# A change to a kernel

A Trainium2 kernel in Tile. Each change is traced through the code before it is run; then its result is given, and at the end why.

## The inputs

From the reference program:

~~~python
D_MODEL = 1024
BATCH = 1
SEQ = 128
DEPTH = 2
DEC_BATCH = 1
DEC_SEQ = 512
PAST_LEN = 128
GRID_W = 64
N_MIXERS = 2
N_SSM_LAYERS = (DEPTH + 1) // 2
N_ATTN_LAYERS = DEPTH // 2
SSM_GROUP = 16
SSM_GROUPS = D_MODEL // SSM_GROUP
SSM_STATE = 64
DT_MIN = 1e-3
DT_MAX = 1e-1
HEAD_DIM = 64
N_HEADS = D_MODEL // HEAD_DIM
N_KV_HEADS = 4
KV_REP = N_HEADS // N_KV_HEADS
WINDOW = 128
ATTN_BLOCK = 128
ROPE_BASE = 10000.0
ROPE_AXIS_DIM = HEAD_DIM // 2
QKV_DIM = (N_HEADS + 2 * N_KV_HEADS) * HEAD_DIM
PEER_HEADS = 8
PEER_NKEYS = 128
PEER_EXPERTS = PEER_NKEYS * PEER_NKEYS
PEER_TOPK = 16
PEER_KEY_DIM = 256
PEER_HALF = PEER_KEY_DIM // 2
PEER_CHUNK = 128
DN_ALPHA = (2 * DEPTH) ** 0.25
DN_BETA = (8 * DEPTH) ** -0.25
LN_EPS = 1e-5
NEG_INF = -1e30
kernel_name = 'hybrid_s5_swa_peer_diffusion_step'
~~~

The reference program's inputs, by name, type and shape:

~~~text
x_prompt: float32 [1, 128, 1024]
x_sample: float32 [1, 512, 1024]
state_ssm_re: float32 [1, 1, 2, 64, 64]
state_ssm_im: float32 [1, 1, 2, 64, 64]
cache_k: float32 [1, 1, 128, 4, 64]
cache_v: float32 [1, 1, 128, 4, 64]
c: float32 [1, 1024]
c_ctx: float32 [1024]
w_mod: float32 [2, 1024, 6144]
b_mod: float32 [2, 6144]
ln_g: float32 [2, 2, 1024]
ln_b: float32 [2, 2, 1024]
ssm_w_in: float32 [1, 1024, 1024]
ssm_a_re: float32 [1, 2, 64, 64]
ssm_a_im: float32 [1, 2, 64, 64]
ssm_log_dt: float32 [1, 2, 64]
ssm_b_re: float32 [1, 2, 64, 64, 16]
ssm_b_im: float32 [1, 2, 64, 64, 16]
ssm_c_re: float32 [1, 2, 64, 16, 64]
ssm_c_im: float32 [1, 2, 64, 16, 64]
ssm_d: float32 [1, 1024]
ssm_w_glu: float32 [1, 1024, 2048]
ssm_w_out: float32 [1, 1024, 1024]
attn_w_qkv: float32 [1, 1024, 1536]
attn_sink: float32 [1, 16]
attn_w_out: float32 [1, 1024, 1024]
peer_w_q: float32 [2, 1024, 2048]
peer_keys: float32 [2, 2, 8, 128, 128]
peer_u: float32 [2, 16384, 1024]
peer_v: float32 [2, 16384, 1024]
~~~

## The kernel

This version passes the check below. Parts that the changes do not touch are left out, as marked.

~~~python
import math
from contextlib import ExitStack
import concourse.bass as bass
import concourse.tile as tile
from concourse import mybir
from concourse.masks import make_identity
F32 = mybir.dt.float32
F16 = mybir.dt.float16
BF16 = mybir.dt.bfloat16
I32 = mybir.dt.int32
U32 = mybir.dt.uint32
AF = mybir.ActivationFunctionType
ALU = mybir.AluOpType
AX = mybir.AxisListType
PSUM = bass.MemoryType.PSUM
DRAM = bass.MemoryType.DRAM
P = 128
D = 1024
KT = D // P
NS = 512
NP = 128
NT = NS + NP
SEGS = ((0, NS), (NS, NT))
TC = 8
NCS = NS // TC
NCP = NP // TC
NCH = NCS + NCP
NG = 64
ALPHA = 4.0 ** 0.25
EPS = 1e-5 / (ALPHA * ALPHA)
SA = 16.0
SW = 64.0
ISC = 1.0 / (SA * SW)
SG = 64.0
IVG = 1.0 / (SG * SW)
NK = 128
TOPK = 16
NH = 8
TG = 32
UB = 6
OG = 16
NTT = NT // P
def rev(ap, dim):
    dims = [list(d) for d in ap.ap]
    st, n = dims[dim]
    dims[dim] = [-st, n]
    return bass.AP(tensor=ap.tensor, offset=ap.offset + st * (n - 1), ap=dims)
class Kern:
    def __init__(self, tc, ins, outs, dbg=None):
        self.tc = tc
        self.nc = tc.nc
        self.i = ins
        self.o = outs
        self.dbg = dbg or {}
    def dump(self, name, ap):
        if name in self.dbg:
            self.nc.sync.dma_start(self.dbg[name], ap)
    def setup(self, ctx):
        nc, tc = self.nc, self.tc
        self.cp = ctx.enter_context(tc.tile_pool(name="cp", bufs=1))
        self.dp = ctx.enter_context(tc.tile_pool(name="dp", bufs=1, space=DRAM))
        self.psA = ctx.enter_context(tc.tile_pool(name="psA", bufs=2, space=PSUM))
        self.psB = ctx.enter_context(tc.tile_pool(name="psB", bufs=2, space=PSUM))
        self.psC = ctx.enter_context(tc.tile_pool(name="psC", bufs=2, space=PSUM))
        cp = self.cp
        self.x = cp.tile([P, KT, NT], F32, name="x")
        self.ident = cp.tile([P, P], F32, name="ident")
        make_identity(nc, self.ident)
        self.ident16 = cp.tile([P, P], F16, name="ident16")
        nc.vector.tensor_copy(self.ident16, self.ident)
        self.ones = cp.tile([P, P], F32, name="ones")
        nc.vector.memset(self.ones, 1.0 / D)
        self.epst = cp.tile([P, 1], F32, name="epst")
        nc.vector.memset(self.epst, EPS)
        self.csil = cp.tile([P, KT, 2], F32, name="csil")
        self.mods = [cp.tile([P, 6, KT, 2], F32, name=f"mods{l}") for l in range(2)]
        self.bmod = cp.tile([P, 2, 48], F32, name="bmod")
        self.lng = cp.tile([P, 2, 2, KT], F32, name="lng")
        self.lnb = cp.tile([P, 2, 2, KT], F32, name="lnb")
        ct = cp.tile([P, KT, 2], F32, name="ct")
# ... lines 81 to 85 left out
        self.iota16 = cp.tile([P, TOPK], F16, name="iota16")
        nc.sync.dma_start(self.iota16, self.i["iota16"])
    def behind(self, ins, after):
        if after is not None:
            self.tc.add_manual_dep(ins.ins, after.ins.name, mybir.DependencyInfo(
                mybir.DependencyClass.Sync, mybir.DependencyReason.DATA), reason="pace")
    def modulation(self, l, js, wp, ring=("wm", 3)):
        nc = self.nc
        for j in js:
            ps = self.psA.tile([P, 1024], F32, tag="lin", name="mod")
            for kt in range(KT):
                w = wp.tile([P, D], F32, tag=ring[0], bufs=ring[1], name="wmod")
                nc.sync.dma_start(w, self.i["w_mod"][l, kt * P:(kt + 1) * P, j * D:(j + 1) * D])
                for n in range(2):
                    nc.tensor.matmul(ps[0:2, n * 512:(n + 1) * 512], self.csil[:, kt, :], w[:, n * 512:(n + 1) * 512],
                                     start=kt == 0, stop=kt == KT - 1)
            row = wp.tile([2, D], F32, tag=ring[0], bufs=ring[1], name="mrow")
            nc.scalar.activation(row, ps[0:2, :], AF.Copy)
            pt = self.psC.tile([P, 512], F32, tag="c", name="modt")
            for dt in range(KT):
                nc.tensor.matmul(pt[:, dt * 2:dt * 2 + 2], row[:, dt * P:(dt + 1) * P], self.ident[0:2, 0:2],
                                 start=True, stop=True)
            m = self.mods[l][:, j]
            nc.vector.tensor_tensor(m, pt[:, 0:16].rearrange("p (k c) -> p k c", c=2),
# ... lines 110 to 116 left out
    def make_h(self, l, j, hh, hl, wp, keep=None, hb=2):
        nc = self.nc
        m = self.mods[l]
        for kt in range(KT):
            h32 = wp.tile([P, NT], F32, tag="h32", bufs=hb, name="h32")
            for c, (a, b) in enumerate(SEGS):
                nc.vector.tensor_scalar(h32[:, a:b], self.x[:, kt, a:b], m[:, j + 1, kt, c:c + 1],
                                        m[:, j, kt, c:c + 1], ALU.mult, ALU.add)
            nc.scalar.activation(hh[:, kt, :], h32, AF.Copy)
            nc.vector.tensor_tensor(hl[:, kt, :], h32, hh[:, kt, :], ALU.subtract)
            if keep is not None:
                keep(kt, h32)
    def lin(self, w, mts, hh, hl, evac, wp, split=None, ring=None):
        nc = self.nc
        for mt in mts:
            rp, tag, bufs = ring or (wp, "w32", 2)
            w32 = rp.tile([P, KT, P], F32, tag=tag, bufs=bufs, name="w32")
            nc.sync.dma_start(w32, w[mt])
            wh = wp.tile([P, KT, P], F16, tag="wh", bufs=2, name="wh")
            wl = wp.tile([P, KT, P], F16, tag="wl", bufs=2, name="wl")
            (split or self.split)(wh, wl, w32, SW)
            ps = self.psA.tile([P, 1024], F32, tag="lin", name="lin")
            for kt in range(KT):
                for n, (ww, h) in enumerate(((wh, hh), (wh, hl), (wl, hh))):
                    for a, b in SEGS:
                        nc.tensor.matmul(ps[:, a:b], ww[:, kt, :], h[:, kt, a:b],
                                         start=kt == 0 and n == 0, stop=kt == KT - 1 and n == 2)
            evac(mt, ps)
    def gate_add(self, l, j):
        nc = self.nc
        def f(mt, ps):
            for c, (a, b) in enumerate(SEGS):
                nc.vector.scalar_tensor_tensor(
                    self.x[:, mt, a:b], ps[:, a:b], self.mods[l][:, j, mt, c:c + 1], self.x[:, mt, a:b],
                    ALU.mult, ALU.add)
        return f
    def layer_norm(self, l, n):
        with self.tc.tile_pool(name="lnp", bufs=1) as wp:
            self._layer_norm(l, n, wp)
    def _layer_norm(self, l, n, wp):
        nc = self.nc
        x = self.x
        ps = self.psA.tile([P, 1024], F32, tag="lin", name="lnm")
        for kt in range(KT):
            for a, b in SEGS:
                nc.tensor.matmul(ps[:, a:b], self.ones, x[:, kt, a:b], start=kt == 0, stop=kt == KT - 1)
        mu = wp.tile([P, NT], F32, tag="mu", bufs=1, name="mu")
        nc.scalar.activation(mu, ps[:, 0:NT], AF.Copy)
        pv = self.psA.tile([P, 1024], F32, tag="lin", name="lnv")
        for kt in range(KT):
            nc.vector.tensor_tensor(x[:, kt, :], x[:, kt, :], mu, ALU.subtract)
            sq = wp.tile([P, NT], F32, tag="sq", bufs=2, name="sq")
            nc.scalar.activation(sq, x[:, kt, :], AF.Square)
            for a, b in SEGS:
                nc.tensor.matmul(pv[:, a:b], self.ones, sq[:, a:b], start=kt == 0, stop=kt == KT - 1)
        ve = wp.tile([P, NT], F32, tag="ve", bufs=1, name="ve")
        nc.vector.tensor_scalar(ve, pv[:, 0:NT], EPS, None, ALU.add)
        sd = wp.tile([P, NT], F32, tag="sd", bufs=1, name="sd")
        nc.scalar.activation(sd, ve, AF.Sqrt)
        rs = wp.tile([P, NT], F32, tag="mu", bufs=1, name="rs")
        nc.vector.reciprocal(rs, sd)
        t = wp.tile([P, NT], F32, tag="sq", bufs=2, name="nt")
# ... lines 179 to 186 left out
    def exp_f32(self, out, x, wp, shape):
        nc = self.nc
        v = nc.vector
        t = lambda n, dt=F32: wp.tile(shape, dt, tag=f"ex{n}", bufs=1, name=f"ex{n}")
        k, r, q, ki = t("k"), t("r"), t("q"), t("i", I32)
        magic = 12582912.0
        v.tensor_scalar(k, x, 1.4426950408889634, magic, ALU.mult, ALU.add)
        v.tensor_scalar(k, k, magic, None, ALU.subtract)
        v.tensor_scalar(k, k, -126.0, 127.0, ALU.max, ALU.min)
        v.scalar_tensor_tensor(r, k, -0.693359375, x, ALU.mult, ALU.add)
# ... lines 197 to 203 left out
    def sincos(self, s, c, th, wp, shape):
        nc = self.nc
        v = nc.vector
        t = lambda n: wp.tile(shape, F32, tag=f"ex{n}", bufs=1, name=f"sc{n}")
        k, r, m = t("k"), t("r"), t("q")
        magic = 12582912.0
        v.tensor_scalar(k, th, 1.0 / (2 * math.pi), magic, ALU.mult, ALU.add)
        v.tensor_scalar(k, k, magic, None, ALU.subtract)
        v.scalar_tensor_tensor(r, k, -6.28125, th, ALU.mult, ALU.add)
        v.scalar_tensor_tensor(r, k, -1.93500518798828125e-3, r, ALU.mult, ALU.add)
# ... lines 214 to 222 left out
    def cmul(self, eng, outr, outi, ar, ai, br, bi, t1, t2):
        eng.tensor_tensor(t1, ai, bi, ALU.mult)
        eng.tensor_tensor(t2, ai, br, ALU.mult)
        eng.tensor_tensor(outr, ar, br, ALU.mult)
        eng.tensor_tensor(outi, ar, bi, ALU.mult)
        eng.tensor_tensor(outr, outr, t1, ALU.subtract)
        eng.tensor_tensor(outi, outi, t2, ALU.add)
    def s5(self, l):
        nc, tc = self.nc, self.tc
        v = nc.vector
        GC = 8
        NC8 = NG // GC
        H = P // 2
        SB = 1024.0
        SU = SA * ISC
        dKK = self.dp.tile([NG, 32, 2, 15 * 16], F16, name="dKK")
        dCA = self.dp.tile([NC8, 4, P, 8 * P], F16, name="dCA")
        dU = self.dp.tile([D, TC, 2, NCH], F16, name="dU")
        dY = self.dp.tile([D, TC, NCH], F32, name="dY")
        outer = ExitStack()
        op = outer.enter_context(tc.tile_pool(name="s5o", bufs=1))
        wp = outer.enter_context(tc.tile_pool(name="s5w", bufs=1))
        wst = ExitStack()
        W = wst.enter_context(tc.tile_pool(name="s5W", bufs=1, side="right")).tile([P, NG, 2, 2, P], F16, name="W")
        A8r = op.tile([P, 2, NG], F32, name="A8r")
        A8i = op.tile([P, 2, NG], F32, name="A8i")
        h0 = op.tile([P, 2, NG], F32, name="h0")
        kst = ExitStack()
        kp = kst.enter_context(tc.tile_pool(name="s5k", bufs=1, side="right"))
        inner = ExitStack()
        ip = inner.enter_context(tc.tile_pool(name="s5i", bufs=1))
        sh = [P, NG]
        ld = lambda name, shape: self._load(ip, name, shape)
        are, aim, ldt = ld("a_re", sh), ld("a_im", sh), ld("log_dt", sh)
        self.modulation(l, (1, 0), wp)
        NB = NG * 16 + 16
        Braw = [ip.tile([P, NB], F32, tag=f"braw{k}", name=f"braw{k}") for k in range(2)]
        for k, n in enumerate(("b_re", "b_im")):
            nc.scalar.dma_start(Braw[k][:, :NG * 16].rearrange("p (g c) -> p g c", c=16), self.i[n])
        Cre, Cim = (kp.tile([P, NG, 16], F32, name=f"c{k}") for k in range(2))
        nc.scalar.dma_start(Cre, self.i["c_re"])
        nc.scalar.dma_start(Cim, self.i["c_im"])
        Bre, Bim = (t[:, :NG * 16].rearrange("p (g c) -> p g c", c=16) for t in Braw)
        nc.scalar.dma_start(self.x, self.i["xT"])
        dmat = kp.tile([P, 16, 16], F32, name="dmat")
        nc.scalar.dma_start(dmat, self.i["dmat"])
        nc.scalar.dma_start(h0, self.i["h0"])
        pt = lambda n, s=sh: ip.tile(s, F32, name=n)
        dt, tr, ti, mag, sn, cs = (pt(n) for n in ("dt", "tr", "ti", "mag", "sn", "cs"))
        self.exp_f32(dt, ldt, ip, sh)
        v.tensor_tensor(tr, are, dt, ALU.mult)
        v.tensor_tensor(ti, aim, dt, ALU.mult)
        self.exp_f32(mag, tr, ip, sh)
        self.sincos(sn, cs, ti, ip, sh)
        Pr, Pi = pt("Pr", [P, 9, NG]), pt("Pi", [P, 9, NG])
        q1, q2 = (ip.tile([P, 512], F32, tag=f"u{k}", name=f"q{k}")[:, :4 * NG].rearrange("p (e g) -> p e g", g=NG)
# ... lines 279 to 289 left out
        PCr, PCi = kp.tile([P, NG, 10], F32, name="PCr"), kp.tile([P, NG, 10], F32, name="PCi")
        for src, b, c, sg in ((Pr, PBr, PCr, 1.0), (Pi, PBi, PCi, -1.0)):
            v.memset(c[:H, :, 9:10], 0.0)
            v.memset(c[H:, :, 0:1], 0.0)
            s3 = src.rearrange("p e g -> p g e")
            nc.scalar.activation(c[:H, :, 0:9], s3[:H], AF.Copy, scale=sg)
            nc.scalar.activation(rev(c[H:, :, 1:10], 2), s3[H:], AF.Copy, scale=sg)
            nc.scalar.activation(rev(b[:H], 2), s3[:H, :, 0:8], AF.Copy)
            nc.scalar.activation(b[H:], s3[H:, :, 0:8], AF.Copy)
        nc.scalar.activation(Cre, Cre, AF.Copy, scale=SW)
        nc.scalar.activation(Cim, Cim, AF.Copy, scale=-SW)
        nc.scalar.activation(dmat, dmat, AF.Copy, scale=SW)
        am, cr, ci, den = pt("am"), pt("cr"), pt("ci"), pt("den")
        v.tensor_scalar(am, Pr[:, 1], 1.0, None, ALU.subtract)
        v.tensor_tensor(den, are, are, ALU.mult)
        v.tensor_tensor(q1[:, 0], aim, aim, ALU.mult)
# ... lines 306 to 309 left out
        v.tensor_tensor(cr, cr, q1[:, 0], ALU.add)
        v.scalar_tensor_tensor(cr, cr, SB, den, ALU.mult, ALU.mult)
        v.tensor_tensor(ci, Pi[:, 1], are, ALU.mult)
        v.tensor_tensor(q2[:, 0], am, aim, ALU.mult)
        v.tensor_tensor(ci, ci, q2[:, 0], ALU.subtract)
        v.scalar_tensor_tensor(ci, ci, SB, den, ALU.mult, ALU.mult)
        for k in range(2):
            v.tensor_copy(A8r[:, k], Pr[:, 8])
# ... lines 318 to 321 left out
        U = self.x.rearrange("p k t -> p (k t)").bitcast(F16).rearrange("p (g h n) -> p g h n", h=2, n=NCH)
        def evac_u(mt, ps):
            us = wp.tile([P, TC, 2, NCH], F16, tag="us", bufs=1, name="us")
            for (a, b), (c, d) in zip(SEGS, ((0, NCS), (NCS, NCH))):
                src = ps[:, a:b].rearrange("p (n s) -> p s n", s=TC)
                nc.scalar.activation(us[:, :, 0, c:d], src, AF.Copy, scale=SU)
                v.scalar_tensor_tensor(us[:, :, 1, c:d], src, SU, us[:, :, 0, c:d], ALU.mult, ALU.subtract)
            nc.scalar.dma_start(dU[mt * P:(mt + 1) * P], us)
            if mt % 4 == 3:
                src = dU[(mt - 3) * P:(mt + 1) * P].rearrange("(g c) s h n -> s c g (h n)", c=16)
                for s in range(TC):
                    nc.sync.dma_start(U[s * 16:(s + 1) * 16, (mt - 3) * 8:(mt + 1) * 8].rearrange("p g h n -> p g (h n)"),
                                      src[s])
        bb = lambda k: (Bre, Bim)[k]
        for gs in (slice(0, 32), slice(32, 64)):
            t1, t2 = (ip.tile([P, 32, 16], F32, tag=f"u{k}", name=f"t{k}") for k in (1, 2))
            bc = lambda a: a[:, gs, None].to_broadcast([P, 32, 16])
            self.cmul(v, Bre[:, gs], Bim[:, gs], bc(cr), bc(ci), Bre[:, gs], Bim[:, gs], t1, t2)
        Bh, Bl = (kp.tile([P, 2, NB], F16, name=f"Bb{k}") for k in "hl")
        for k in range(2):
            v.memset(Braw[k][:, NG * 16:], 0.0)
            nc.scalar.activation(Bh[:, k], Braw[k], AF.Copy)
            v.tensor_tensor(Bl[:, k], Braw[k], Bh[:, k], ALU.subtract)
        G4 = 4
        def state_weights(k):
            gs = slice(k * G4, (k + 1) * G4)
            AB = ip.tile([P, G4, 2, 8, 16], F32, tag="AB", bufs=2, name="AB")
            u1 = ip.tile([P, G4, 8, 16], F32, tag="u1", name="u1")
            u2 = ip.tile([P, G4, 8, 16], F32, tag="u2", name="u2")
            e4 = lambda a: a[:, gs, :, None].to_broadcast([P, G4, 8, 16])
            b4 = lambda a: a[:, gs, None, :].to_broadcast([P, G4, 8, 16])
            self.cmul(v, AB[:, :, 0], AB[:, :, 1], e4(PBr), e4(PBi), b4(bb(0)), b4(bb(1)), u1, u2)
            ABs = ip.tile([P, 2, G4, 2, P], F16, tag="ABs", bufs=2, name="ABs")
            fl = AB.rearrange("p g r s c -> p g r (s c)")
            nc.scalar.activation(ABs[:, 0], fl, AF.Copy)
            v.tensor_tensor(ABs[:, 1], fl, ABs[:, 0], ALU.subtract)
            for j in range(G4):
                pt_ = self.psB.tile([P, 512], F32, tag="b", name="wt")
                for r in range(2):
                    for n in range(2):
                        mm = nc.tensor.matmul(pt_[:, (2 * r + n) * P:(2 * r + n + 1) * P], ABs[:, n, j, r],
                                              self.ident16, start=True, stop=True)
                ev = nc.scalar.activation(W[:, k * G4 + j].rearrange("p r h m -> p (r h m)"), pt_, AF.Copy)
            return mm, ev
        KKt = {}
        late = []
        def store(dst, src):
            late.append((dst, src))
            if len(late) > 2:
                nc.scalar.dma_start(*late.pop(0))
        def carry(k, g2):
            g0 = k * G4 + 2 * g2
            gs = slice(g0, g0 + 2)
            CA = kp.tile([P, 2, 2, 10, 16], F32, tag="CA", bufs=3, name="CA")
            u1 = kp.tile([P, 2, 10, 16], F32, tag="v1", name="v1")
            u2 = kp.tile([P, 2, 10, 16], F32, tag="v2", name="v2")
            e4 = lambda a: a[:, gs, :, None].to_broadcast([P, 2, 10, 16])
            b4 = lambda a: a[:, gs, None, :].to_broadcast([P, 2, 10, 16])
            self.cmul(nc.gpsimd, CA[:, 0], CA[:, 1], e4(PCr), e4(PCi), b4(Cre), b4(Cim), u1, u2)
            return CA
        def kernels(k, g2, CA, mm, ev):
            if g2 == 0:
                KKt[1] = [self.psC.tile([P, 512], F32, tag="c", name=n) for n in ("kf", "kb")]
            pf, pb = KKt[1]
            g0 = k * G4 + 2 * g2
            CAs = kp.tile([P, 2, 2, 2, 10, 16], F16, tag="CAs", bufs=3, name="CAs")
            self.behind(nc.scalar.activation(CAs[:, 0], CA, AF.Copy), ev)
            nc.gpsimd.tensor_tensor(CAs[:, 1], CA, CAs[:, 0], ALU.subtract)
            store(dCA[g0 // GC, (g0 % GC) // 2].rearrange("p (z m) -> p z m", m=P),
                  CAs.rearrange("p n r j e c -> p (n r j) (e c)")[:, :, 16:144])
            for j in range(2):
                g, q = g0 + j, 2 * g2 + j
                for d, pp in ((0, pf), (1, pb)):
                    rows = slice(d * H, (d + 1) * H)
                    for r in range(2):
                        for n, (bt, cn) in enumerate(((Bh, 0), (Bl, 0), (Bh, 1))):
                            i = nc.tensor.matmul(pp[32 * q:32 * q + 32, :P], bt[rows, r, g * 16:g * 16 + 32],
                                             CAs[rows, cn, r, j, 2 * d:2 * d + 8].rearrange("p e c -> p (e c)"),
                                             start=r == 0 and n == 0, stop=r == 1 and n == 2,
                                             skip_group_check=True, tile_position=(d * H, 32 * q))
                            self.behind(i, mm)
                            mm = None
            if g2 == 0:
                return
            KK = kp.tile([P, 16, 16], F32, tag="KK", bufs=2, name="KK")
            pf3 = pf[:, :P].rearrange("p (e c) -> p e c", c=16)
            pb3 = pb[:, :P].rearrange("p (e c) -> p e c", c=16)
            nc.scalar.activation(KK[:, 7:15], pf3, AF.Copy, scale=1.0 / SB)
            nc.scalar.activation(KK[:, 0:7], pb3[:, 0:7], AF.Copy, scale=1.0 / SB)
            nc.scalar.activation(KK[:, 15], pb3[:, 7], AF.Copy, scale=1.0 / SB)
            nc.gpsimd.tensor_tensor(KK[:, 7], KK[:, 7], KK[:, 15], ALU.add)
            nc.gpsimd.tensor_tensor(KK[:, 7], KK[:, 7], dmat[:, k], ALU.add)
            if k % 2 == 0:
                KKt[0] = kp.tile([P, 2, 2, 240], F16, tag="KKs", bufs=2, name="KKs")
            KKs = KKt[0]
            kf = KK[:, 0:15].rearrange("p e c -> p (e c)")
            nc.scalar.activation(KKs[:, k % 2, 0], kf, AF.Copy)
            nc.gpsimd.tensor_tensor(KKs[:, k % 2, 1], kf, KKs[:, k % 2, 0], ALU.subtract)
            if k % 2:
                store(dKK[(k - 1) * 4:(k + 1) * 4].rearrange("(a q) c h k -> (q c) a (h k)", q=4),
                      KKs.rearrange("p a h k -> p a (h k)"))
        pend = []
        for k in range(NG // G4):
            mm, ev = state_weights(k)
            if k == 1:
                self.make_h(l, 0, hh, hl, ip, hb=1)
            if 2 <= k < 2 + KT:
                self.lin(self.i["ssm_w_in"], (k - 2,), hh, hl, evac_u, wp)
            for g2 in range(2):
                pend.append((k, g2, carry(k, g2)))
            while pend and 3 * (2 * pend[0][0] + pend[0][1]) <= 4 * k:
                kernels(*pend.pop(0), mm, ev)
        inner.close()
        st = ExitStack()
        sp = st.enter_context(tc.tile_pool(name="s5s", bufs=1))
        Rs = sp.tile([P, NCS, 2, NG], F32, name="Rs")
        Rp = sp.tile([P, NCP, 2, NG], F32, name="Rp")
        P3 = ((0, 0), (0, 1), (1, 0))
        SR = 1.0 / (SB * SA)
        for g0 in range(0, NG, 3):
            n = min(3, NG - g0)
            ps = self.psB.tile([P, 512], F32, tag="b", name="sin")
            for j in range(n):
                for r in range(2):
                    for m, (a, b) in enumerate(P3):
                        mm = nc.tensor.matmul(ps[:, (2 * j + r) * NCH:(2 * j + r + 1) * NCH], W[:, g0 + j, r, a],
                                         U[:, g0 + j, b], start=m == 0, stop=m == 2)
            pv = ps[:, :2 * n * NCH].rearrange("p (g r c) -> p c r g", r=2, c=NCH)
            nc.scalar.activation(Rs[:H, :, :, g0:g0 + n], pv[:H, :NCS], AF.Copy, scale=SR)
            v.tensor_scalar(rev(Rs[H:, :, :, g0:g0 + n], 1), pv[H:, :NCS], SR, None, ALU.mult)
            ev = nc.scalar.activation(Rp[:H, :, :, g0:g0 + n], pv[:H, NCS:], AF.Copy, scale=SR)
            v.tensor_scalar(rev(Rp[H:, :, :, g0:g0 + n], 1), pv[H:, NCS:], SR, None, ALU.mult)
        for z in pend:
# ... lines 455 to 457 left out
        def step(R, i, prev):
            a = sp.tile([P, 2, NG], F32, tag="ra", bufs=3, name="ra")
            b = sp.tile([P, 2, NG], F32, tag="rb", bufs=3, name="rb")
            v.tensor_tensor(a, prev, A8r, ALU.mult)
            v.tensor_tensor(b, rev(prev, 1), A8i, ALU.mult)
            v.tensor_tensor(a, a, R[:, i], ALU.add)
            v.tensor_tensor(R[:, i], a, b, ALU.add)
# ... lines 465 to 471 left out
        yp = yst.enter_context(tc.tile_pool(name="s5y", bufs=1, side="right"))
        y2 = ExitStack()
        yq = y2.enter_context(tc.tile_pool(name="s5q", bufs=1, side="right"))
        Wf = W.rearrange("p g r h m -> p (g r h m)")
        M = Wf[:, :NG * 2 * P].rearrange("p (g n m) -> p g n m", n=2, m=P)
        CAb = Wf[:, NG * 2 * P:NG * 3 * P].rearrange("p (b q n r j m) -> p b q n r j m", b=2, q=4, n=2, r=2, j=2)
        for gs in (slice(0, NG // 2), slice(NG // 2, NG)):
            mk = dKK[gs, :16].rearrange("g c h k -> c g h k")
            for s in range(TC):
                for n in range(2):
                    nc.gpsimd.dma_start(M[s * 16:(s + 1) * 16, gs, n], mk[:, :, n, (7 - s) * 16:(7 - s) * 16 + P])
        Hsb = Wf[:, NG * 3 * P:NG * 3 * P + 8 * GC * NCH].rearrange("p (b n r g c) -> p b n r g c", b=2, n=2, r=2, g=GC)
        yh = yp.tile([P, KT, NT], F16, name="yh")
        yl = yp.tile([P, KT, NT], F16, name="yl")
        def regroup(k):
            yt = yq.tile([P, TC, NCH], F32, tag="yt", bufs=2, name="yt")
            nc.sync.dma_start(yt, dY[k * P:(k + 1) * P])
            for a, b, c, d in ((0, NS, 0, NCS), (NS, NT, NCS, NCH)):
                src = yt[:, :, c:d].rearrange("p t n -> p n t")
                nn = lambda z: z[:, k, a:b].rearrange("p (n t) -> p n t", t=TC)
                nc.scalar.activation(nn(yh), src, AF.Copy, scale=SA)
                v.scalar_tensor_tensor(nn(yl), src, SA, nn(yh), ALU.mult, ALU.subtract)
        for k in range(NC8):
            gs = slice(k * GC, (k + 1) * GC)
            CA = CAb[:, k % 2]
            nc.sync.dma_start(CA.rearrange("p q n r j m -> p q (n r j m)"), dCA[k].rearrange("q p z -> p q z"))
            Hn = yq.tile([P, 2, GC, NCH], F32, tag="Hn", bufs=2, name="Hn")
            hv = Hn.rearrange("p r g n -> p n r g")
            v.memset(Hn[:H, :, :, NCS:NCS + 1], 0.0)
            v.memset(Hn[H:, :, :, NCH - 1:NCH], 0.0)
            nc.gpsimd.tensor_scalar(Hn[:H, :, :, 0], h0[:H, :, gs], SA, 1.0, ALU.mult, ALU.mult)
            nc.gpsimd.tensor_scalar(Hn[H:, :, :, NCS - 1], h0[H:, :, gs], SA, 1.0, ALU.mult, ALU.mult)
            nc.scalar.activation(hv[:H, 1:NCS], Rs[:H, :NCS - 1, :, gs], AF.Copy, scale=SA)
            v.tensor_scalar(hv[H:, :NCS - 1], rev(Rs[H:, :NCS - 1, :, gs], 1), SA, None, ALU.mult)
            nc.scalar.activation(hv[:H, NCS + 1:], Rp[:H, :NCP - 1, :, gs], AF.Copy, scale=SA)
            v.tensor_scalar(hv[H:, NCS:NCH - 1], rev(Rp[H:, :NCP - 1, :, gs], 1), SA, None, ALU.mult)
            Hs = Hsb[:, k % 2]
            nc.scalar.activation(Hs[:, 0], Hn, AF.Copy)
            v.tensor_tensor(Hs[:, 1], Hn, Hs[:, 0], ALU.subtract)
            yg = yq.tile([P, GC, NCH], F32, tag="yg", bufs=2, name="yg")
            for b in range(2):
                ps = self.psB.tile([P, 512], F32, tag="b", name="y")
                for j in range(4):
                    jj = b * 4 + j
                    g = k * GC + jj
                    for n, (w, h) in enumerate(P3):
                        o = ps[:, j * NCH:(j + 1) * NCH]
                        nc.tensor.matmul(o, M[:, g, w], U[:, g, h], start=n == 0, stop=False)
                        for r in range(2):
                            nc.tensor.matmul(o, CA[:, jj // 2, w, r, jj % 2], Hs[:, h, r, jj], start=False,
                                             stop=n == 2 and r == 1)
                nc.scalar.activation(yg[:, b * 4:b * 4 + 4].rearrange("p g n -> p (g n)"), ps[:, :4 * NCH],
                                     AF.Gelu_apprx_tanh, scale=ISC)
            dst = dY[k * P:(k + 1) * P].rearrange("(g c) t n -> t c g n", c=16)
            for t in range(TC):
# ... lines 527 to 535 left out
        gp = outer.enter_context(tc.tile_pool(name="s5g", bufs=1))
        gh = gp.tile([P, KT, NT], F16, name="gh")
        gl = gp.tile([P, KT, NT], F16, name="gl")
        sg = {}
        def evac_g(mt, ps):
            j = mt - 8
            if j >= 0:
                sg[j] = gp.tile([P, NT], F32, tag="sg", bufs=2, name="sg")
                nc.scalar.activation(sg[j], ps[:, :NT], AF.Sigmoid, scale=ISC)
            else:
                o = gp.tile([P, NT], F32, tag="go", bufs=2, name="go")
                v.scalar_tensor_tensor(o, ps[:, :NT], SA * ISC, sg[mt], ALU.mult, ALU.mult)
                nc.scalar.activation(gh[:, mt], o, AF.Copy)
                v.tensor_tensor(gl[:, mt], o, gh[:, mt], ALU.subtract)
        self.lin(self.i["ssm_w_glu"], [m + o for m in range(8) for o in (8, 0)], yh, yl, evac_g, wp)
        self.lin(self.i["ssm_w_out"], range(KT), gh, gl, self.gate_add(l, 2), wp)
# ... lines 552 to 557 left out
    def attention(self, l):
# ... lines 559 to 561 left out
        op = outer.enter_context(tc.tile_pool(name="ao", bufs=1))
        wp = outer.enter_context(tc.tile_pool(name="aw", bufs=1))
        ld = lambda n, sh, dt=F32: self._load(op, n, sh, dt=dt)
        oh = op.tile([P, KT, NT], F16, name="oh")
        ol = op.tile([P, KT, NT], F16, name="ol")
        NKT = NT + P
        qh, ql = (op.tile([P, KT, NT], F16, name=f"q{k}") for k in "hl")
        kh, kl = (op.tile([P, 4, NKT], F16, name=f"k{k}") for k in "hl")
        vh, vl = (op.tile([P, NTT + 1, 256], F16, name=f"v{k}") for k in "hl")
        SP = 16384.0
        SL = 0.125 / (SA * SA)
        sink = ld("sink", [P, 16])
        nsink = op.tile([P, 16], F32, name="nsink")
        v.tensor_scalar(nsink, sink, -1.0, None, ALU.mult)
        mask, idb = ld("mask", [P, 2, P], BF16), op.tile([P, P], BF16, name="idb")
        v.tensor_copy(idb, self.ident)
        hst = ExitStack()
        hp = hst.enter_context(tc.tile_pool(name="ah", bufs=1))
# ... lines 580 to 582 left out
        hh = hp.tile([P, KT, NT], F16, name="hh")
        hl = hp.tile([P, KT, NT], F16, name="hl")
        self.make_h(l, 0, hh, hl, hp)
        def evac(mt, ps):
            hi, lo = (qh[:, mt], ql[:, mt]) if mt < 8 else (kh[:, mt - 8, :NT], kl[:, mt - 8, :NT])
            raw = hp.tile([P, NS], F32, tag="raw", bufs=2, name="raw")
            nc.scalar.activation(raw, ps[:, :NS], AF.Copy, scale=1.0 / SW)
            self.split(hi[:, NS:], lo[:, NS:], ps[:, NS:NT], 1.0 / SW)
            if mt >= 8:
                ko = hp.tile([64, P], F32, tag="ko", bufs=2, name="ko")
                nc.scalar.activation(ko, ps[:64, NS:NT], AF.Copy, scale=ISC)
                nc.sync.dma_start(self.o["k"][mt - 8], ko)
            pr = self.psB.tile([P, 512], F32, tag="b", name="rot")
            nc.tensor.matmul(pr, perm, raw, start=True, stop=True)
            rot = hp.tile([P, NS], F32, tag="rot", bufs=2, name="rot")
            v.tensor_tensor(rot, pr, sn, ALU.mult)
            v.tensor_tensor(raw, raw, cs, ALU.mult)
            v.tensor_tensor(rot, rot, raw, ALU.add)
            nc.scalar.activation(hi[:, :NS], rot, AF.Copy)
            v.tensor_tensor(lo[:, :NS], rot, hi[:, :NS], ALU.subtract)
        self.lin(self.i["attn_w_qk"], [8, 9, 10, 11] + list(range(8)), hh, hl, evac, wp)
        self.split(kh[:, :, NT:], kl[:, :, NT:], kc, SA)
        self.split(vh[:, NTT], vl[:, NTT], vc, SA)
        wv = hp.tile([P, KT, 256], F32, name="wv")
        nc.sync.dma_start(wv, self.i["attn_w_v"])
        wvh = hp.tile([P, KT, 256], F16, name="wvh")
        wvl = hp.tile([P, KT, 256], F16, name="wvl")
        self.split(wvh, wvl, wv, SW)
        for tt in range(NTT):
            ps = self.psC.tile([P, 512], F32, tag="c", name="v")
            ts = slice(tt * P, (tt + 1) * P)
            for kt in range(KT):
                for n, (h, w) in enumerate(((hh, wvh), (hl, wvh), (hh, wvl))):
                    nc.tensor.matmul(ps[:, :256], h[:, kt, ts], w[:, kt, :], start=kt == 0 and n == 0,
                                     stop=kt == KT - 1 and n == 2)
            self.split(vh[:, tt], vl[:, tt], ps[:, :256], 1.0 / SW)
            if tt == 4:
                vo = hp.tile([P, 256], F32, name="vo")
                nc.scalar.activation(vo, ps[:, :256], AF.Copy, scale=ISC)
                nc.sync.dma_start(self.o["v"], vo)
        hst.close()
        sst = ExitStack()
        sp = sst.enter_context(tc.tile_pool(name="as", bufs=1))
        P3 = ((0, 0), (0, 1), (1, 0))
        Q, K, V = (qh, ql), (kh, kl), (vh, vl)
        def probs(b, kv):
            blk = [NTT] + list(range(max(0, b - 1), min(4, b + 2))) if b < 4 else [4]
            nk = len(blk)
            rm, Z, nm, es = (sp.tile([P, 4], F32, tag=n, bufs=2, name=n) for n in ("rm", "Z", "nm", "es"))
            Ps = []
            for r in range(4):
                h = kv * 4 + r
                po = 64 * (h % 2)
                rows = slice(po, po + 64)
                ps = (self.psB.tile([P, 512], F32, tag="b", name="lg") if r % 3 else self.psC.tile([P, 512], F32, tag="c", name="lg"))
                runs = [(0, blk[0], 1)] + ([(1, blk[1], nk - 1)] if nk > 1 else [])
                for c0, k0, n in runs:
                    for m, (i, j) in enumerate(P3):
                        nc.tensor.matmul(ps[:, c0 * P:(c0 + n) * P], Q[i][rows, h // 2, b * P:(b + 1) * P],
                                         K[j][rows, kv, k0 * P:(k0 + n) * P], start=m == 0, stop=m == 2 and c0 == 0,
                                         tile_position=(po, 0), skip_group_check=True)
                for e, on in ((0, 0 < b < 4), (1, b < 3)):
                    if on:
                        c0 = P if e == 0 else (nk - 1) * P
                        nc.tensor.matmul(ps[:, c0:c0 + P], idb, mask[:, e], start=False, stop=True,
                                         skip_group_check=True)
                v.tensor_reduce(rm[:, r:r + 1], ps[:, :nk * P], AX.X, ALU.max)
                v.scalar_tensor_tensor(nm[:, r:r + 1], rm[:, r:r + 1], -SL, nsink[:, h:h + 1], ALU.mult, ALU.min)
                Pt = sp.tile([P, 512], F32, tag="P", bufs=12, name="P")
                nc.scalar.activation(Pt[:, :nk * P], ps[:, :nk * P], AF.Exp, bias=nm[:, r:r + 1], scale=SL,
                                     accum_out=Z[:, r:r + 1])
                Ps.append(Pt)
# ... lines 655 to 658 left out
            for r in range(4):
                nc.gpsimd.tensor_scalar(Ps[r][:, :nk * P], Ps[r][:, :nk * P], Z[:, r:r + 1], 1.0, ALU.mult, ALU.mult)
            return b, kv, blk, Ps
        def values(b, kv, blk, Ps):
            nk = len(blk)
            PT = [sp.tile([P, 4, 512], F16, tag=f"PT{n}", bufs=2, name=f"PT{n}") for n in range(2)]
            for k0 in range(0, nk, 2):
                pp = self.psA.tile([P, 1024], F32, tag="lin", name="pT")
                n = min(2, nk - k0)
                for j in range(n):
                    for r in range(4):
                        nc.tensor.transpose(pp[:, j * 512 + r * P:j * 512 + (r + 1) * P],
                                            Ps[r][:, (k0 + j) * P:(k0 + j + 1) * P], self.ident)
                fl = lambda t: t[:, k0:k0 + n].rearrange("p k q -> p (k q)")
                self.split(fl(PT[0]), fl(PT[1]), pp[:, :n * 512], SP)
            po_ = self.psC.tile([P, 512], F32, tag="c", name="av")
            for e in range(2):
                for k in range(nk):
                    for m, (i, j) in enumerate(P3):
                        nc.tensor.matmul(
                            po_[64 * e:64 * e + 64, :256].rearrange("p (a q) -> p a q", q=P),
                            V[i][:, blk[k], kv * 64:kv * 64 + 64],
                            PT[j][:, k].rearrange("p (a e q) -> p e a q", e=2, q=P)[:, e],
                            start=k == 0 and m == 0, stop=k == nk - 1 and m == 2, skip_group_check=True,
                            tile_position=(0, 64 * e))
            o3 = po_[:, :256].rearrange("p (a q) -> p a q", q=P)
# ... lines 685 to 697 left out
        self.layer_norm(l, 0)
    def split_pool(self, hi, lo, src, scale):
        self.nc.scalar.activation(hi, src, AF.Copy, scale=scale)
        self.nc.scalar.activation(src, src, AF.Copy, scale=scale)
        self.nc.gpsimd.tensor_tensor(lo, src, hi, ALU.subtract)
    def split(self, hi, lo, src, scale):
        self.nc.scalar.activation(hi, src, AF.Copy, scale=scale)
        self.nc.vector.scalar_tensor_tensor(lo, src, scale, hi, ALU.mult, ALU.subtract)
    def peer(self, l, early=52, vb=4):
        nc, tc = self.nc, self.tc
        v = nc.vector
        dG = self.dp.tile([NS // TG, P, NK, TG], F32, name=f"dG{l}")
        dS = self.dp.tile([early, P, NS], F32, name=f"dS{l}")
        outer = ExitStack()
        up = outer.enter_context(tc.tile_pool(name="pu", bufs=1))
        hh = up.tile([P, KT, NT], F16, name="hh")
        hl = up.tile([P, KT, NT], F16, name="hl")
        htok = up.tile([P, D], F32, name="htok")
        gsp = up.tile([P, NH * TOPK], F32, name="gsp")
        isp = up.tile([P, NH * TOPK], I32, name="isp")
        def u_tile(j, split):
            u32 = up.tile([P, KT, P], F32, tag="u32", bufs=UB, name="u32")
            nc.sync.dma_start(u32, self.i["uT"][l, j])
            uh = up.tile([P, KT, P], F16, tag="uh", bufs=2, name="uh")
            ul = up.tile([P, KT, P], F16, tag="ul", bufs=2, name="ul")
            split(uh, ul, u32, SW)
            ps = self.psB.tile([P, 512], F32, tag="b", name="su")
# ... lines 725 to 728 left out
            gs = up.tile([P, NS], F32, tag="gs", bufs=3, name="gs")
# ... lines 730 to 732 left out
        ap = ast.enter_context(tc.tile_pool(name="pa", bufs=1, side="right"))
        keys = ap.tile([P, 16, NK], F32, name="keys")
        nc.sync.dma_start(keys, self.i["keys"][l])
        def keep(kt, h32):
            ps = self.psC.tile([P, 512], F32, tag="c", name="ht")
            nc.tensor.transpose(ps[:, :P], h32[:, NS:NT], self.ident)
            nc.scalar.activation(htok[:, kt * P:(kt + 1) * P], ps[:, :P], AF.Copy)
        self.make_h(l, 3, hh, hl, ap, keep)
        Vt = ap.tile([P, 16, NTT, TOPK], F32, name="Vt")
        It = ap.tile([P, 16, NTT, TOPK], U32, name="It")
        top = ap.tile([P, NTT, NH, TOPK], F32, name="top")
        pos = ap.tile([P, NTT, NH, TOPK], U32, name="pos")
        def top16(vals, idxs, src):
            v.max(vals[:, 0:8], src)
            v.max_index(idxs[:, 0:8], vals[:, 0:8], src)
            v.match_replace(src, vals[:, 0:8], src, -3.0e38)
            v.max(vals[:, 8:16], src)
            v.max_index(idxs[:, 8:16], vals[:, 8:16], src)
        def evac_q(mt, ps):
            qT = ap.tile([P, NT], F32, tag="qT", bufs=2, name="qT")
            nc.scalar.activation(qT, ps[:, :NT], AF.Copy, scale=ISC)
            sc = ap.tile([P, NTT, NK], F32, tag="sc", bufs=2, name="sc")
            p1 = self.psC.tile([P, 512], F32, tag="c", name="s1")
            p2 = self.psC.tile([P, 512], F32, tag="c", name="s2")
# ... lines 757 to 763 left out
            if mt % 2:
                h = mt // 2
                cand = ap.tile([P, NTT, TOPK, TOPK], F32, tag="cand", bufs=2, name="cand")
# ... lines 767 to 772 left out
        iota = ap.tile([P, P, OG], F16, name="iota")
# ... lines 774 to 776 left out
        for tt in list(range(4)) + [4]:
            ab = ap.tile([P, 2, NH, TOPK], I32, tag="ab", bufs=1, name="ab")
# ... lines 779 to 781 left out
            ab16 = ap.tile([P, 2, NH, TOPK], F16, tag="ab16", bufs=1, name="ab16")
            v.tensor_copy(ab16, ab)
            If = ap.tile([P, 16, TOPK], F16, tag="If", bufs=1, name="If")
            v.tensor_copy(If, It[:, :, tt])
            idx = ap.tile([P, 2, NH, TOPK], F32, tag="idx", bufs=2, name="idx")
            for c in range(2):
                eq = ap.tile(sh4, F16, tag="eq", bufs=2, name="eq")
# ... lines 789 to 793 left out
            gt = ap.tile([P, NH, TOPK], F32, tag="gt", bufs=2, name="gt")
            v.tensor_tensor(gt, top[:, tt], top[:, tt, :, 0:1].to_broadcast([P, NH, TOPK]), ALU.subtract)
            nc.scalar.activation(gt, gt, AF.Exp)
            sm = ap.tile([P, NH], F32, tag="sm", bufs=2, name="sm")
# ... lines 798 to 806 left out
            pt = self.psC.tile([P, 512], F32, tag="c", name="tr")
            for n, z in enumerate((idx[:, 0], idx[:, 1], gt)):
                nc.tensor.transpose(pt[:, n * P:(n + 1) * P], fl(z), self.ident)
            tT = ap.tile([P, 4, P], F16, tag="tT", bufs=2, name="tT")
# ... lines 811 to 813 left out
            for og in range(P // OG):
                shg = [P, P, OG]
                bc = lambda n: tT[:, n, None, og * OG:(og + 1) * OG].to_broadcast(shg)
                A = ap.tile(shg, F16, tag="A1", bufs=2, name="A1")
                B = ap.tile(shg, F16, tag="A2", bufs=1, name="A2")
                Bh = ap.tile(shg, F16, tag="Bh", bufs=2, name="Bh")
                Bl = ap.tile(shg, F16, tag="Bl", bufs=1, name="Bl")
# ... lines 821 to 825 left out
                if o0 == 0:
                    Gs = ap.tile([P, NK, TG], F32, tag="Gs", bufs=1, name="Gs")
                for t0 in range(0, OG, 4):
                    pg = self.psC.tile([P, 512], F32, tag="c", name="g")
# ... lines 830 to 840 left out
        bp = bst.enter_context(tc.tile_pool(name="pb", bufs=1, side="right"))
        acc = bp.tile([P, D], F32, name="acc")
        nc.gpsimd.memset(acc, 0.0)
        junk = bp.tile([P, D], BF16, name="junk")
        GR = 2
        def gather(k0, after):
            rows = []
            for k in range(k0, k0 + GR):
                r = bp.tile([P, 2 * D], F32, tag="row", bufs=2 * GR, name="row")
                self.behind(nc.gpsimd.indirect_dma_start(
                    out=r, out_offset=None, in_=self.i["uv"],
                    in_offset=bass.IndirectOffsetOnAxis(ap=isp[:, k:k + 1], axis=0)), after)
                rows.append(r)
            return k0, rows
        def consume(grp, after):
            k0, rows = grp
            dots = bp.tile([P, GR], F32, tag="dots", bufs=3, name="dots")
            for n, r in enumerate(rows):
                i = v.scalar_tensor_tensor(junk, r[:, :D], 1.0, htok, ALU.mult, ALU.mult,
                                           accum_out=dots[:, n:n + 1])
                if n == 0:
                    self.behind(i, after)
            nc.scalar.activation(dots, dots, AF.Gelu_apprx_tanh, scale=1.0 / SA)
            v.tensor_tensor(dots, dots, gsp[:, k0:k0 + GR], ALU.mult)
            for n, r in enumerate(rows):
                v.scalar_tensor_tensor(acc, r[:, D:], dots[:, n:n + 1], acc, ALU.mult, ALU.add)
# ... lines 867 to 871 left out
        def act_tile(j):
            b, jj = divmod(j, vb)
            if jj == 0:
                Gt[b] = bp.tile([P, NS // TG, vb, TG], F32, tag="G", bufs=2, name="G")
                nc.sync.dma_start(Gt[b], dG[:, :, b * vb:(b + 1) * vb].rearrange("a p j t -> p a j t"))
            if j < early:
                gs = up.tile([P, NS], F32, tag="gs", bufs=3, name="gs")
# ... lines 879 to 883 left out
            ah = bp.tile([P, NS], F16, tag="ah", bufs=2 * vb, name="ah")
            al = bp.tile([P, NS], F16, tag="al", bufs=2 * vb, name="al")
            nc.scalar.activation(ah, gs, AF.Copy)
            v.tensor_tensor(al, gs, ah, ALU.subtract)
            v32 = up.tile([P, D], F32, tag="u32", bufs=UB, name="v32")
            nc.sync.dma_start(v32, self.i["vj"][l, j])
            vh = bp.tile([P, D], F16, tag="vh", bufs=2 * vb, name="vh")
            vl = bp.tile([P, D], F16, tag="vl", bufs=2 * vb, name="vl")
# ... lines 892 to 894 left out
        for b in range(nblk):
            nxt = []
            for d0 in range(0, KT, 2):
# ... lines 898 to 908 left out
                ps = self.psA.tile([P, 1024], F32, tag="lin", name="o")
# ... lines 910 to 925 left out
        for d in range(KT):
            ps = self.psC.tile([P, 512], F32, tag="c", name="at")
# ... lines 928 to 933 left out
    def _load(self, pool, name, shape, tag=None, dt=F32):
        t = pool.tile(shape, dt, name=name, tag=tag or name)
        self.nc.sync.dma_start(t, self.i[name])
        return t
# ... lines 938 to 975 left out
    at = np.where((d[:, None] // 32) % 2 == 0, tok // 64, tok % 64).astype(np.float32) * inv[d % 16][:, None]
# ... lines 977 to 991 left out
def program(tc, ins, outs):
    k = Kern(tc, ins, outs)
    with ExitStack() as ctx:
        k.setup(ctx)
        k.s5(0)
        k.peer(0)
        k.attention(1)
        k.peer(1)
        tc.nc.sync.dma_start(outs["y"], k.x)
_OUTS = {
# ... lines 1002 to 1006 left out
def kernel(**inputs):
# ... lines 1008 to 1013 left out
    for n, a in f.items():
        arrays[f"in_{n}"] = a
        ins[n] = nc.dram_tensor(f"in_{n}", a.shape, mybir.dt.from_np(a.dtype), kind="ExternalInput").ap()
    for n, shape in _OUTS.items():
        outs[n] = nc.dram_tensor(f"out_{n}", shape, F32, kind="ExternalOutput").ap()
# ... lines 1019 to 1034 left out
~~~

## The check

Each version is built for the chip and then run in the instruction-level simulator with its race detector on. The run must end, and the outputs must be finite and agree with the reference within bounds. A version can fail by a data race, a semaphore race, a deadlock, NaN or inf, wrong values, a read of memory that it has not written, or a refusal by the build. The simulator fills memory that was never written with NaN and refuses most reads of bytes that still belong to an earlier tile. Tile gives a tile its slot at its first write; tiles of one tag take their slots in the order in which the code first writes them, while other ready work may be reordered; a deadlock over slots is found when the kernel is built. The race detector takes semaphore waits and drains, with what follows from them, as order. Queue order serves between TensorE's matmuls and transposes, except in the row-tile case below; on another engine it does not order a compute instruction's write after an earlier compute instruction's read, whatever the distance. It also counts as data races, when nothing orders them, two engines on one PSUM bank and 32-partition quadrant, reads included; two matmuls from different row tiles of one tiling mode into one bank and quadrant; and two Pool instructions in which different Q7 cores both read or both write the same 16 partitions, the cores being counted from each operand's start partition. A wait on an engine's compute instruction covers its earlier compute instructions. Most reads of SBUF or PSUM bytes last written under another tensor's name are refused, padding included.

## Change 1, to the kernel above

~~~diff
--- before.py
+++ after.py
@@ -264,7 +264,7 @@
         nc.scalar.dma_start(Cim, self.i["c_im"])
         Bre, Bim = (t[:, :NG * 16].rearrange("p (g c) -> p g c", c=16) for t in Braw)
         nc.scalar.dma_start(self.x, self.i["xT"])
-        dmat = kp.tile([P, 16, 16], F32, name="dmat")
+        dmat = ip.tile([P, 16, 16], F32, tag="AB", bufs=2, name="dmat")
         nc.scalar.dma_start(dmat, self.i["dmat"])
         nc.scalar.dma_start(h0, self.i["h0"])
         pt = lambda n, s=sh: ip.tile(s, F32, name=n)
@@ -298,7 +298,10 @@
             nc.scalar.activation(b[H:], s3[H:, :, 0:8], AF.Copy)
         nc.scalar.activation(Cre, Cre, AF.Copy, scale=SW)
         nc.scalar.activation(Cim, Cim, AF.Copy, scale=-SW)
-        nc.scalar.activation(dmat, dmat, AF.Copy, scale=SW)
+        dm16 = kp.tile([P, 2, 16, 16], F16, name="dm16")
+        self.split(dm16[:, 0], dm16[:, 1], dmat, SW)
+        idSB = kp.tile([P, P], F16, name="idSB")
+        nc.scalar.activation(idSB, self.ident, AF.Copy, scale=SB)
         am, cr, ci, den = pt("am"), pt("cr"), pt("ci"), pt("den")
         v.tensor_scalar(am, Pr[:, 1], 1.0, None, ALU.subtract)
         v.tensor_tensor(den, are, are, ALU.mult)
@@ -391,32 +394,28 @@
                   CAs.rearrange("p n r j e c -> p (n r j) (e c)")[:, :, 16:144])
             for j in range(2):
                 g, q = g0 + j, 2 * g2 + j
-                for d, pp in ((0, pf), (1, pb)):
+                for d, pp, e0, ne in ((0, pf, 0, 8), (1, pf, 9, 1), (1, pb, 2, 7)):
                     rows = slice(d * H, (d + 1) * H)
                     for r in range(2):
                         for n, (bt, cn) in enumerate(((Bh, 0), (Bl, 0), (Bh, 1))):
-                            i = nc.tensor.matmul(pp[32 * q:32 * q + 32, :P], bt[rows, r, g * 16:g * 16 + 32],
-                                             CAs[rows, cn, r, j, 2 * d:2 * d + 8].rearrange("p e c -> p (e c)"),
-                                             start=r == 0 and n == 0, stop=r == 1 and n == 2,
-                                             skip_group_check=True, tile_position=(d * H, 32 * q))
+                            i = nc.tensor.matmul(pp[32 * q:32 * q + 32, :ne * 16], bt[rows, r, g * 16:g * 16 + 32],
+                                                 CAs[rows, cn, r, j, e0:e0 + ne].rearrange("p e c -> p (e c)"),
+                                                 start=e0 != 9 and r == 0 and n == 0, stop=r == 1 and n == 2,
+                                                 skip_group_check=True, tile_position=(d * H, 32 * q))
                             self.behind(i, mm)
                             mm = None
             if g2 == 0:
                 return
-            KK = kp.tile([P, 16, 16], F32, tag="KK", bufs=2, name="KK")
-            pf3 = pf[:, :P].rearrange("p (e c) -> p e c", c=16)
-            pb3 = pb[:, :P].rearrange("p (e c) -> p e c", c=16)
-            nc.scalar.activation(KK[:, 7:15], pf3, AF.Copy, scale=1.0 / SB)
-            nc.scalar.activation(KK[:, 0:7], pb3[:, 0:7], AF.Copy, scale=1.0 / SB)
-            nc.scalar.activation(KK[:, 15], pb3[:, 7], AF.Copy, scale=1.0 / SB)
-            nc.gpsimd.tensor_tensor(KK[:, 7], KK[:, 7], KK[:, 15], ALU.add)
-            nc.gpsimd.tensor_tensor(KK[:, 7], KK[:, 7], dmat[:, k], ALU.add)
+            for n in range(2):
+                nc.tensor.matmul(pf[:, :16], idSB, dm16[:, n, k], start=False, stop=n == 1, skip_group_check=True)
+            KK = kp.tile([P, 240], F32, tag="KK", bufs=2, name="KK")
+            nc.scalar.activation(KK[:, 112:240], pf[:, :P], AF.Copy, scale=1.0 / SB)
+            nc.scalar.activation(KK[:, 0:112], pb[:, :112], AF.Copy, scale=1.0 / SB)
             if k % 2 == 0:
                 KKt[0] = kp.tile([P, 2, 2, 240], F16, tag="KKs", bufs=2, name="KKs")
             KKs = KKt[0]
-            kf = KK[:, 0:15].rearrange("p e c -> p (e c)")
-            nc.scalar.activation(KKs[:, k % 2, 0], kf, AF.Copy)
-            nc.gpsimd.tensor_tensor(KKs[:, k % 2, 1], kf, KKs[:, k % 2, 0], ALU.subtract)
+            nc.scalar.activation(KKs[:, k % 2, 0], KK, AF.Copy)
+            nc.gpsimd.tensor_tensor(KKs[:, k % 2, 1], KK, KKs[:, k % 2, 0], ALU.subtract)
             if k % 2:
                 store(dKK[(k - 1) * 4:(k + 1) * 4].rearrange("(a q) c h k -> (q c) a (h k)", q=4),
                       KKs.rearrange("p a h k -> p a (h k)"))
~~~

### Trace

1. The hunks, in order.
- Hunk 1: `dmat` moves from pool `kp` to pool `ip`, tag "AB", `bufs=2`. It shares the ring with the `AB` tiles of `state_weights`.
- Hunk 2: the in-place scale of `dmat` is replaced by `self.split` into a new F16 tile `dm16` [128,2,16,16] in `kp`. A new F16 tile `idSB` [128,128] holds `ident` times `SB`.
- Hunk 3a: the matmul loop gets three entries. (d=0, `pf`, e 0:8), (d=1, `pf`, e 9:10, never `start`), (d=1, `pb`, e 2:9). `tile_position=(d * H, 32 * q)` is unchanged.
- Hunk 3b: two full-array matmuls add `idSB` times `dm16[:, n, k]` into `pf[:, :16]`. `KK` becomes [128,240]. One ScalarE copy and two GpSimd adds are removed.
- Hunk 3c: the hi/lo split into `KKs` reads `KK` directly.

2. Tag "AB": can the ring deadlock? Two slots, each sized to `AB`: 4·2·8·16·4 = 4096 bytes; `dmat` needs 1024. First writes in code order: `dmat` takes slot 0, `AB` of k=0 slot 1, `AB` of k=1 needs slot 0. The last readers of `dmat` are the two instructions of `self.split(dm16[:, 0], dm16[:, 1], dmat, SW)`. They depend only on the `dmat` load and on fresh space in `kp`, nothing from `state_weights`. `dmat` is released early, and later uses read `dm16`, which lives in `kp` past `inner.close()`. No cycle forms.

3. New names: who writes them? `split` writes `dm16[:, 0]` on ScalarE and `dm16[:, 1]` on VectorE, both whole. `idSB` is written whole from `self.ident`; 1024.0 is exact in F16. Both are SBUF operands on engines that may use them. Space: `kp` loses 1024 bytes, gains 1024 + 256, and `KK` shrinks by 64 bytes per slot. Growth is small and the sum is skipped.

4. Do the values match? Old `KK` blocks 7:15 came from `pf` (CAs e 0:8, rows 0:64). Blocks 0:7 came from `pb` columns 0:112 (e 2:9, rows 64:128), and `pb3[:, 7]` (e = 2+7 = 9) was added to block 7, with `dmat·SW`. New: block 7 is columns 112:128 of `KK`, copied from `pf[:, 0:16]`. The e0=9 group adds into `pf[32q:32q+32, :16]`. The `idSB` matmul adds SB·SW·dmat, and `scale=1.0 / SB` leaves SW·dmat. `pb[:, :112]` is e 2:9, ne·16 = 112. The arithmetic agrees, provided the additions land in order.

5. Written-bits. The Trainium skill, "PSUM — Partial Sum Buffer", states that a starting matmul clears the bits of its whole bank on the quadrants it writes, and that others add where the bit is set.
- g2=0, j=0: q=0, the e0=0 group starts on `pf[0:32, :128]`, and its six matmuls set columns 0:128. The e0=9 group has `start` False and adds on columns 0:16. The `pb` group starts in a different tile, so a different bank.
- j=1: q=1, partitions 32:64. g2=1: q=2 and q=3. Each start touches only its own quadrant.
- The `idSB` matmuls come after q=3 and find columns 0:16 set in all four quadrants, so they add.
The bit state gives the intended sum.

6. Row tiles against banks. Before the change, d=0 (`tile_position=(0, 32q)`, operand rows 0:64) wrote only `pf`, and d=1 (`tile_position=(64, 32q)`, rows 64:128) wrote only `pb`. Each row tile had its own PSUM tile. After the change, for k=0, g2=0, j=0:
- matmuls 1 to 6: tile (0, 0), K=64, M=32, output `pf[0:32, 0:128]`;
- matmuls 7 to 12: tile (64, 0), K=64, M=32, output `pf[0:32, 0:16]`;
- matmuls 13 to 18: tile (64, 0), output `pb[0:32, 0:112]`.
Matmuls 6 and 7 have the same tiling shape, 64 rows by 32 columns, sit on different row tiles, and write the same bank, the same quadrant and overlapping columns. Both are TensorE instructions, adjacent in code order.

7. Does anything order matmul 7 after matmul 6? The candidates:
- `self.behind(i, mm)` followed by `mm = None`: only the first matmul of the call gets an edge. For matmul 7 `after` is None and `behind` adds nothing.
- Operand waits of matmul 7: it reads `Bh[64:128]` and `CAs[64:128, 0, 0, 0, 9:10]`. Their writers are ScalarE, VectorE and GpSimd instructions that ran before matmul 1. None follows matmul 6, so no wait leads from 6 to 7.
- Tile's own tracking: two TensorE instructions on one bank get queue order only.
- Queue order: the check accepts it between TensorE instructions except across row tiles, and lists two matmuls from different row tiles of one tiling mode into one bank and quadrant as a data race.
The Trainium skill, "PSUM — Partial Sum Buffer", also says that different row tiles cannot access one bank at once, that software must synchronize them, and that such a pair raises the collision error at four or more fp32 columns. Here the overlap is 16 columns. The pair is unordered, and it is present in every `kernels` call.

8. When is it met? `kernels` runs when 3·(2k'+g2) ≤ 4k. At k=0, `pend` holds (0,0) and (0,1); 0 ≤ 0 pops (0,0), and 3 ≤ 0 stops. So the first call, at k=0, already holds the pair for q=0 and q=1. A middle trip, k=8: limit 32, entries up to 2k'+g2 = 10 have run, each with two such pairs. At k=15: limit 60, entries up to index 20; the rest go through `for z in pend:`, whose body at lines 455 to 457 is left out. All 64 groups repeat the pattern.

9. Remaining places. The `idSB` matmuls use the full 128-row array, a different tiling mode from the 64×32 tiles; the preceding matmul is the (64, 96) write to `pb`. The check's clause names one tiling mode, so this is secondary, and it first occurs at k=1, after the pair of step 6. The PSUM readers are now two ScalarE copies, both tracked by Tile against the matmuls of their tile. The removed GpSimd adds carried waits on ScalarE writes of `KK`; the remaining GpSimd subtract reads `KK` and `KKs[:, k % 2, 0]`, both ScalarE-written, and gets its own wait. `KK[:, 0:112]` and `KK[:, 112:240]` cover all 240 columns. Rows 16:32 of each quadrant use `Bh` columns up to 63·16+32 = 1040 = `NB`, written through the memset tail.

10. Weighing. The slot ring, the new tiles, the written-bits and the arithmetic close in steps 2 to 5. The printed lines show no operand the build should refuse. The fault of steps 6 and 7 holds on every schedule, since no semaphore separates the (0, 32q) and (64, 32q) matmuls into `pf`, and it appears in the first `kernels` call. The forecast is a data race, a PSUM bank conflict across row tiles on `pf`.

Verdict before the run: it fails with a data race (chance of passing: 10 in 100).

### Result

The version failed with a data race.

~~~text
PsumBankConflict: PSUM bank conflict (core 0): PE WRITE(kf_437) and the earlier PE WRITE(kf_437) both use PSUM bank 6, partitions 0-31, and nothing orders them: the earlier instruction is PE instruction #102 and engine PE is only synchronized with PE instructions through #80. PSUM collision: two Tensor Engine matmuls from different row tiles (stationary operands at SBUF partitions 0 and 64, tiling mode 64x32) write the same PSUM bank quadrant (partitions 0-31 and 0-31) without ordering. The PE array runs different row tiles of one tiling mode concurrently; on trn2 this is NRT error 1004 (PSUM_COLLISION) at 4 or more fp32 columns per matmul and silently wrong sums at 1-2 columns.
Prior Instruction I-447 :  PE Matmult out=[dt.float32@kf_437_set:[[512, 32], [1, 128]]] in=[dt.float16@CAs_439_set+960:[[1280, 64], [1, 128]], dt.float16@Bbh_375_set+1040:[[2080, 64], [1, 32]]] start_tensor_calc=False stop_tensor_calc=True tile_size=(64, 32) tile_position=(0, 0) ldweights=False 
Current Instruction I-448 :  PE Matmult out=[dt.float32@kf_437_set:[[512, 32], [1, 16]]] in=[dt.float16@CAs_439_set+82064:[[1280, 64], [1, 16]], dt.float16@Bbh_375_set+133120:[[2080, 64], [1, 32]]] start_tensor_calc=False stop_tensor_calc=False tile_size=(64, 32) tile_position=(64, 0) ldweights=False 
~~~

## Trying a fix

Step 6 found this: I-447 is matmul 6, tile (0, 0), columns 0:128 of `kf_437`; I-448 is matmul 7, tile (64, 0), columns 0:16. A repair must keep row tile 64 out of `pf`; zeros in `PCr`, `PCi` at `[:H, :, 9:10]` permit full rows.

~~~diff
--- before.py
+++ after.py
@@ -395,6 +395,6 @@
             for j in range(2):
                 g, q = g0 + j, 2 * g2 + j
-                for d, pp, e0, ne in ((0, pf, 0, 8), (1, pf, 9, 1), (1, pb, 2, 7)):
-                    rows = slice(d * H, (d + 1) * H)
+                for d, pp, e0, ne in ((0, pf, 0, 8), (0, pf, 9, 1), (1, pb, 2, 7)):
+                    rows = slice(d * H, P if e0 else H)
                     for r in range(2):
                         for n, (bt, cn) in enumerate(((Bh, 0), (Bl, 0), (Bh, 1))):
~~~

The e0=9 matmuls now contract all 128 rows at tile (0, 32q); rows 0:64 of `CAs` hold zeros there, so the sum is unchanged. Every writer of `pf` starts at row 0, and the tiling modes differ, as with the `mask` matmul in `probs`. No space or instruction is added. The risk is that mixed 64x32, 128x32 and 128x128 modes in one bank are refused, or that a later fault was hidden; both look small. Chance of passing: 88 in 100.

The patched version passed the check.

The pass confirms that full-height e=9 matmuls at row 0 satisfy the detector and keep the sums within bounds; the patched version was not run on a chip. The patch cures the fault: no row-64 tile writes `pf`. It gives up the half-height form of the e=9 group, half of whose rows now multiply zeros. "must keep row tile 64 out of `pf`" is too strong: a semaphore wait between the two groups would also order them.

## Why change 1 failed

The rule is in the message and in the Trainium skill, "PSUM — Partial Sum Buffer": different row tiles of one tiling mode must not write one bank quadrant unsynchronized. Before the change no wait was needed, since row 0 wrote only `pf` and row 64 only `pb`. A chip would be harmed by the failing version: at 16 columns, message and skill page both give error 1004.

The trace in hindsight. Steps 6 and 7 decided it, and their conclusion holds. One detail of step 7 is false: the operands of matmul 7, in `Bh` and `CAs[:, 0]`, are written by ScalarE alone, not by VectorE and GpSimd as well. Step 8 leaned on the left-out body of `for z in pend:` for the late calls only, and step 5's "a different tile, so a different bank" holds from PSUM padding. Step 9's doubt about the full-array `idSB` matmuls into `pf` is settled for the checker alone, and only beside row-0 tiles: the patched version keeps them, but no row-64 tile writes `pf` there. The `dmat` ring, `dm16` and `idSB` of steps 2 and 3 also stand unchanged there. The sums of steps 4 and 5 did not run to the end in the failing version; the patched version keeps their order of additions and its outputs agree.

To carry over. When a change redirects a row-tiled matmul group to another PSUM tile, list each group's `tile_position` row, tile size, bank and quadrant; two row tiles of one tiling mode on one bank quadrant without an order between them are a fault, which can be cured, for example, by an order (a semaphore wait or a drain), separate PSUM tiles, or a full-height matmul whose added rows contribute zero or belong in the sum.
